# A change to a kernel

A Trainium2 kernel in Tile. Each change is traced through the code before it is run; then its result is given, and at the end why.

## The inputs

From the reference program:

~~~python
D_MODEL = 1024
BATCH = 1
SEQ = 512
DEPTH = 1
H_A = 8
DK_A = 64
DV_A = 64
W_A = H_A * DV_A
CONV_K = 4
CHUNK = 64
H_B = 8
DH_B = 64
W_B = H_B * DH_B
HI = 8
DI = 64
TOPK_MAX = 256
Q_BLOCK = 128
ROT_DIM = DH_B // 4
ROPE_THETA = 500000.0
D_FF = 2816
PLE_DIM = 256
EPS = 1e-6
MIX_SIZES = (W_A, W_A, W_A, W_A, H_A, H_A,
             W_B, W_B, W_B, HI * DI, DI, HI,
             D_MODEL, D_MODEL)
MIX_COLS = sum(MIX_SIZES)
kernel_name = "hybrid_gdn_dsa_macaron_layer"
_drawn_inputs = setup_inputs
def setup_inputs(seed: int = 0) -> dict:
    key = jax.random.key(seed)
    ks = iter(jax.random.split(key, 40))
    f32 = jnp.float32
    L, D = DEPTH, D_MODEL
    def nrm(shape, fan_in):
        return jax.random.normal(next(ks), shape, f32) * (fan_in ** -0.5)
    def gain(shape):
        return 1.0 + 0.02 * jax.random.normal(next(ks), shape, f32)
    x = jax.random.normal(next(ks), (BATCH, SEQ, D), f32)
    p = jax.random.normal(next(ks), (DEPTH, BATCH, SEQ, PLE_DIM), f32)
    a_log = jnp.log(jax.random.uniform(next(ks), (L, H_A), f32, 1.0, 16.0))
    dt = jnp.exp(jax.random.uniform(next(ks), (L, H_A), f32, math.log(0.001), math.log(0.1)))
    dt_bias = dt + jnp.log(-jnp.expm1(-dt))
    return {
        "x": x,
        "p": p,
        "ffn1_norm_pre": gain((L, D)),
        "ffn1_norm_post": gain((L, D)),
        "ffn1_w_in": nrm((L, D, 2 * D_FF), D),
        "ffn1_w_out": nrm((L, D_FF, D), D_FF),
        "mix_norm_pre": gain((L, D)),
        "mix_norm_post": gain((L, D)),
        "mix_w_in": nrm((L, D, MIX_COLS), D),
        "conv_w": nrm((L, CONV_K, 3 * W_A), CONV_K),
        "a_log": a_log,
        "dt_bias": dt_bias,
        "dn_norm_g": gain((L, DV_A)),
        "idx_k_norm_g": gain((L, DI)),
        "w_br_a": nrm((L, W_A, D), W_A),
        "w_br_b": nrm((L, W_B, D), W_B),
        "mix_w_out": nrm((L, D, D), D),
        "ffn2_norm_pre": gain((L, D)),
        "ffn2_norm_post": gain((L, D)),
        "ffn2_w_in": nrm((L, D, 2 * D_FF), D),
        "ffn2_w_out": nrm((L, D_FF, D), D_FF),
        "ple_norm_pre": gain((L, D)),
        "ple_norm_post": gain((L, D)),
        "ple_w_gate": nrm((L, D, D), D),
        "ple_w_proj": nrm((L, PLE_DIM, D), PLE_DIM),
    }
def setup_inputs(seed=0):
    import zlib
    import numpy as np
    out = dict(_drawn_inputs(seed))
    spreads = {}
    factors = {'ffn1_norm_post': 3.006,
     'mix_norm_post': 4.682,
     'dn_norm_g': 16.342,
     'idx_k_norm_g': 30.776,
     'ffn2_norm_pre': 22.813,
     'ffn2_norm_post': 35.961,
     'ple_norm_pre': 32.154,
     'ple_norm_post': 23.688}
    for name, (base, spread) in spreads.items():
        noise = np.random.default_rng([zlib.crc32(name.encode()), seed]).standard_normal(out[name].shape)
        drawn = base * np.exp(spread * noise) if base else spread * noise
        out[name] = __import__('jax').numpy.asarray(drawn.astype(out[name].dtype))
    for name, factor in factors.items():
        out[name] = (out[name] * factor).astype(out[name].dtype)
    return out
~~~

## The kernel

This version passes the check below. Parts that the changes do not touch are left out, as marked.

~~~python
from contextlib import ExitStack
import concourse.bass as bass
import concourse.tile as tile
from concourse import mybir
from concourse._compat import with_exitstack
F32 = mybir.dt.float32
F32R = mybir.dt.float32r
AF = mybir.ActivationFunctionType
ALU = mybir.AluOpType
AX = mybir.AxisListType
PSUM = bass.MemoryType.PSUM
DRAM = bass.MemoryType.DRAM
T = 512
D = 1024
KT = 8
FT = 22
EPS = 1e-6
BIG = 1e30
FILL = -3.3e38
TAKEN = -3.4e38
C_ID, C_G, C_TRI, C_CB, C_COS, C_SIN = 0, 128, 136, 264, 392, 424
C_N = 456
P_CONV, P_ALOG, P_DT, P_DN, P_IK = 0, 48, 56, 64, 128
P_N = 192
G_F1, G_MIX, G_F2, G_PLE = 0, 2, 4, 6
@with_exitstack
def layer_kernel(ctx, tc, x, pT, wf1, wo1, wfm, wsm, wtm, wbr, wout, wf2, wo2, wgate, wproj,
                 gains, consts, params, out, dbg=None):
    nc = tc.nc
    V, A, G, PE, SY = nc.vector, nc.scalar, nc.gpsimd, nc.tensor, nc.sync
    cp = ctx.enter_context(tc.tile_pool(name="cp", bufs=1))
    wp = ctx.enter_context(tc.tile_pool(name="wp", bufs=3))
    up = ctx.enter_context(tc.tile_pool(name="up", bufs=1))
    sp = ctx.enter_context(tc.tile_pool(name="sp", bufs=2))
    hp = ctx.enter_context(tc.tile_pool(name="hp", bufs=1))
    dp = ctx.enter_context(tc.tile_pool(name="dp", bufs=1, space=DRAM))
    pp_ = ctx.enter_context(tc.tile_pool(name="psum", bufs=4, space=PSUM))
    class Env:
        pass
    env = Env()
    def pool(name, side="left"):
        return tc.tile_pool(name=name, bufs=1, reuse_waits="tile", side=side)
    def mmp(name="mm"):
        return pp_.tile([128, 512], F32, name=name, tag="mm")
    def axp(name="ax"):
        return pp_.tile([128, 512], F32, name=name, tag="ax")
    def dump(name, ap):
        if dbg is not None and name in dbg:
            SY.dma_start(dbg[name], ap)
    cst = cp.tile([128, C_N], F32, name="cst")
    prm = cp.tile([128, P_N], F32, name="prm")
# ... lines 52 to 56 left out
    ones = cp.tile([128, 128], F32, name="ones")
    V.memset(ones, 1.0)
    mhalf = cp.tile([128, 32], F32, name="mhalf")
    V.memset(mhalf, -0.5)
    def rsqrt(out_, in_, n, inner=None):
        e = mhalf[:, :n]
        if inner:
            e = e.rearrange("p (a b) -> p a b", b=inner)
        G.tensor_tensor(out_, in_, e, op=ALU.pow)
    def gain_row(i):
        return bass.AP(tensor=gains.tensor, offset=gains.offset + i * D, ap=[[0, 128], [1, D]])
    def wchunk(src, n=1024, dst=None):
        raw = wp.tile([128, 1024], F32, name="raw", tag="raw", bufs=2)
        SY.dma_start(raw[:, :n], src)
        if dst is None:
            hi = wp.tile([128, 1024], F32R, name="whi", tag="whi", bufs=3)
            lo = wp.tile([128, 1024], F32R, name="wlo", tag="wlo", bufs=3)
        else:
            hi, lo = dst
        A.copy(hi[:, :n], raw[:, :n])
        V.tensor_sub(lo[:, :n], raw[:, :n], hi[:, :n].bitcast(F32))
        return hi, lo
    def mm3(ps, l, r, start, stop):
        PE.matmul(ps, l[0], r[0], start=start, stop=False)
        PE.matmul(ps, l[0], r[1], start=False, stop=False)
        PE.matmul(ps, l[1], r[0], start=False, stop=stop)
    def cols(pair, a, b):
        return pair[0][:, a:b], pair[1][:, a:b]
    def tr(dst, src, n=128):
        PE.transpose(dst, src, ident[:n, :n])
    SEG = (slice(0, 256), slice(256, 512))
    ALL = slice(0, T)
    def new_u():
        return (up.tile([128, KT, T], F32R, name="uhi"), up.tile([128, KT, T], F32R, name="ulo"))
    def u_at(u, k, n):
        return u[0][:, k, n], u[1][:, k, n]
    def inv_rms(ss, half):
        ms = sp.tile([128, 1], F32, name="ms", bufs=4)
        f = 4.0 if half else 1.0
        V.tensor_scalar(ms, ss, f / D, f * EPS, op0=ALU.mult, op1=ALU.add)
        r = sp.tile([128, 1], F32, name="rinv", bufs=4)
        rsqrt(r, ms, 1)
        return r
    def first_u(tt, h, u, t):
        hs = sp.tile([128, 1], F32, name="hs", bufs=4)
# ... lines 102 to 104 left out
        for j in range(2):
            pt = axp("put")
            for i in range(4):
                k = 4 * j + i
                tr(pt[:, i * 128:(i + 1) * 128], t[:, k * 128:(k + 1) * 128])
            for i in range(4):
                k = 4 * j + i
# ... lines 112 to 116 left out
    def make_u(tt, h, gn, u, t):
        hs = sp.tile([128, 1], F32, name="hs", bufs=4)
# ... lines 119 to 122 left out
        for j in range(2):
            pt = axp("put")
            for i in range(4):
                k = 4 * j + i
                tr(pt[:, i * 128:(i + 1) * 128], t[:, k * 128:(k + 1) * 128])
            pv = pt.rearrange("p (a b) -> p a b", b=128)
            ks = slice(4 * j, 4 * j + 4)
            A.copy(u[0][:, ks, tk], pv)
            V.tensor_sub(u[1][:, ks, tk], pv, u[0][:, ks, tk].bitcast(F32))
    def out_proj(nj, load, lhs, order1, order2, held, half, ys, gp, finish, evac=None, lead=0, held0=0):
        sums = [sp.tile([128, 2], F32, name=f"sums{tt}", bufs=1) for tt in range(4)]
        junk = env.tail.tile([128, T], F32, name="junk")
        def part(ps, tt, w, j, start, stop):
            tk = slice(tt * 128, tt * 128 + 128)
            for i in range(2):
                mm3(ps, lhs(2 * j + i, tk), cols(w, i * 512, i * 512 + 512), start and i == 0, stop and i == 1)
        def done(tt, ch, ps):
            c = slice(ch * 512, ch * 512 + 512)
            src = ps
            if evac is not None:
                src = evac(tt, c, ps)
            A.activation(junk, src, AF.Square, accum_out=sums[tt][:, ch:ch + 1])
            V.tensor_tensor(ys[tt][:, c], src, gp[:, c], op=ALU.mult)
        def close(tt):
            ss = sp.tile([128, 1], F32, name="ss", bufs=4)
            V.tensor_tensor(ss, sums[tt][:, 0:1], sums[tt][:, 1:2], op=ALU.add)
            finish(tt, inv_rms(ss, half))
        for ch, order in ((0, order1), (1, order2)):
# ... lines 151 to 170 left out
    def start_tiles(tiles, u):
        for si, n in enumerate(SEG):
            for i, (w, r, ev) in enumerate(tiles):
                ps = (mmp if si == 0 else axp)("p0")
                for k in range(KT):
                    mm3(ps[:r, n], cols(w, k * r, (k + 1) * r), u_at(u, k, n), k == 0, k == KT - 1)
                ev(n, ps)
    def sandwich_tail(h, ys, gn, u):
        def finish(tt, r):
            V.scalar_tensor_tensor(h[:, tt, :], ys[tt], r, h[:, tt, :], op0=ALU.mult, op1=ALU.add)
            make_u(tt, h, gn, u, ys[tt])
        return finish
    def start_weights(fp, wf, n, slots):
        for i in range(n):
            dst = None
            if i >= slots:
                c = 14 + 2 * (i - slots)
                dst = (fp.tile([128, 1024], F32R, name=f"xh{i}", tag=f"hid{c}"),
                       fp.tile([128, 1024], F32R, name=f"xl{i}", tag=f"hid{c + 1}"))
            yield wchunk(wf[i], dst=dst)
    def ffn(fp, wf, wo, h, u, gi, gn_i, first):
        env.tail = fp
        hid = [None] * FT
        g = {}
        def ev(f, part):
            def run(n, ps):
                if part == 0:
                    if f == 2 and len(first) == 6:
                        t = g[f] = fp.tile([128, T], F32, name="gt", tag="gt")
                    else:
                        t = g[f] = sp.tile([128, T], F32, name="gt", tag="t512", bufs=2)
                    A.activation(t[:, n], ps[:, n], AF.Silu)
                else:
                    t = g[f]
                    V.tensor_tensor(t[:, n], ps[:, n], t[:, n], op=ALU.mult)
                    A.copy(hid[f][:, 0, n], t[:, n])
                    V.tensor_sub(hid[f][:, 1, n], t[:, n], hid[f][:, 0, n].bitcast(F32))
            return run
        def hid_tile(f):
            return fp.tile([128, 2, T], F32R, name=f"hid{f}")
# ... lines 211 to 222 left out
        gp = fp.tile([128, D], F32, name="gp")
        gn = fp.tile([128, D], F32, name="gn")
        A.dma_start(gp, gain_row(gi))
        A.dma_start(gn, gain_row(gn_i))
        ys = [fp.tile([128, D], F32, name=f"ys{tt}") for tt in range(4)]
        u2 = new_u()
        def load(ch, j, a):
            dst = None
            if a is not None:
                dst = [fp.tile([128, 1024], F32R, name=f"xo{a}{i}", tag=f"hid{14 + 2 * a + i}") for i in range(2)]
            return wchunk(wo[ch, j], dst=dst)
# ... lines 234 to 237 left out
    hdram = dp.tile([128, 4, D], F32, name="hdram")
    gd = dp.tile([16, 128, T], F32, name="gd")
    ybd = dp.tile([128, KT, T], F32, name="ybd")
    dgd = dp.tile([4, 32, 32, 32], F32, name="dgd")
    zd = dp.tile([4, 32, 32, 32], F32, name="zd")
    rowd = dp.tile([2, 4, 8, 128], F32, name="rowd")
    h = hp.tile([128, 4, D], F32, name="h", tag="hz")
    with pool("f1") as fp:
        xt = [fp.tile([128, D], F32, name=f"ys{i}") for i in range(2)]
# ... lines 247 to 249 left out
        gn = fp.tile([128, D], F32, name="gn")
# ... lines 251 to 269 left out
    with pool("mx") as mx:
        mix_pool = ExitStack()
        mp = mix_pool.enter_context(pool("mixp"))
        sm = mp.tile([128, 4, 88], F32, name="sm")
        def fm_mm(ps, w):
            for k in range(KT):
                mm3(ps, cols(w, k * 128, (k + 1) * 128), u_at(u, k, ALL), k == 0, k == KT - 1)
        def conv_mm(j):
            w = wchunk(wfm[j])
            ps = mmp("pc")
            fm_mm(ps, w)
            y = sp.tile([128, T], F32, name="cy", tag="t512", bufs=2)
            cw = prm[:, P_CONV + 4 * j:P_CONV + 4 * j + 4]
            A.activation(y, ps, AF.Copy, scale=cw[:, 3:4])
            for i in (2, 1, 0):
                d = 3 - i
                V.scalar_tensor_tensor(y[:, d:], ps[:, :T - d], cw[:, i:i + 1], y[:, d:], op0=ALU.mult, op1=ALU.add)
            if j < 8:
                dst = (qT, kT)[j // 4][:, j % 4, :]
            else:
                dst = mx.tile([128, T], F32, name="vfm", tag="gst", bufs=3)
            A.activation(dst, y, AF.Silu)
            return dst
        def conv_tr(j, dst):
            pr = j % 4
            pt = axp("pct")
            for c in range(4):
                tr(pt[:, c * 128:c * 128 + 128], dst[:, c * 128:c * 128 + 128])
            pt = pt.rearrange("p (c h d) -> p c h d", h=2, d=64)
            hs = slice(2 * pr, 2 * pr + 2)
            def by_head(a):
                return a[:, :, hs][:, :, :, None].to_broadcast([128, 4, 2, 64])
            def tok(a):
                return a[:, :, pr * 128:pr * 128 + 128].rearrange("p c (h d) -> p c h d", d=64)
            if j < 8:
                sq = mx.tile([128, T], F32, name="sq", tag="grl", bufs=2).rearrange("p (c h d) -> p c h d", h=2, d=64)
                A.activation(sq, pt, AF.Square)
                V.tensor_reduce((ssq, ssk)[j // 4][:, :, hs], sq, axis=AX.X, op=ALU.add)
            if j >= 8:
                V.tensor_tensor(tok(vbt), pt, by_head(rkb), op=ALU.mult)
            elif j >= 4:
                V.tensor_tensor(tok(kd), pt, by_head(ex[:, 2]), op=ALU.mult)
        def gate_ev(j):
            t = mx.tile([128, T], F32, name="gst", bufs=3)
            def run(n, ps):
                A.activation(t[:, n], ps[:, n], AF.Tanh, scale=0.5)
                if n.stop == T:
                    SY.dma_start(gd[j], t)
            return run
        def gate_tile(j):
            w = wchunk(wfm[12 + j])
            pg = mmp("pg")
            fm_mm(pg, w)
            gate_ev(j)(ALL, pg)
        def gate_load(j):
            t = mx.tile([128, T], F32, name="grl", bufs=2)
            SY.dma_start(t, gd[j])
            return t
        def tm_mm(ps, tt, w):
            for k in range(KT):
                c = (k % 4) * 256
                mm3(ps, u_at(u, k, slice(tt * 128, tt * 128 + 128)), cols(w[k // 4], c, c + 256), k == 0, k == KT - 1)
        def tm_group(g, evac, after=None):
            for ch in range(2):
                w = [wchunk(wtm[4 * g + 2 * ch + i]) for i in range(2)]
                for tt in range(4):
                    ps = mmp("ptm")
                    tm_mm(ps[:, :256], tt, w)
                    evac(tt, slice(ch * 256, ch * 256 + 256), ps[:, :256])
                    if after is not None:
                        after()
        sx = [(mp if t in ("kT", "kd", "qT") else mx).tile([128, 2, 1024], F32R, name=f"sx{t}", tag=t)
              for t in ("kT", "kd", "qT", "oa", "ol")]
        sx = [(t[:, 0], t[:, 1]) for t in sx]
        smT = sp.tile([128, T], F32, name="smT", tag="t512", bufs=2)
        xqi = mp.tile([128, 4, T], F32, name="xqi", tag="vbt")
# ... lines 346 to 352 left out
        for si, n in enumerate(SEG):
            psum = (mmp if si == 0 else axp)
            def gate(j):
                ps = psum("p0")
                for k in range(KT):
                    mm3(ps[:, n], cols(w_g[j], k * 128, (k + 1) * 128), u_at(u, k, n), k == 0, k == KT - 1)
                gev[j](n, ps)
            def small():
                ps = psum("p0")
                for k in range(KT):
                    mm3(ps[:88, n], cols(w_s, k * 88, (k + 1) * 88), u_at(u, k, n), k == 0, k == KT - 1)
                A.copy(smT[:88, n], ps[:88, n])
            if si == 1:
                small()
# ... lines 367 to 383 left out
        qT = mp.tile([128, 4, T], F32, name="qT", tag="qT")
        pst = axp("psmt")
        for tt in range(4):
            tr(pst[:, tt * 88:(tt + 1) * 88], smT[:88, tt * 128:(tt + 1) * 128], 88)
        A.copy(sm, pst[:, 0:352].rearrange("p (t c) -> p t c", c=88))
        dump("sm", sm)
        def rope(x, hd):
            xv = x.rearrange("p t (h d) -> p t h d", d=64)
            a, b = xv[:, :, :, 0:8], xv[:, :, :, 8:16]
            cb = cos[:, :, None, :].to_broadcast([128, 4, hd, 8])
            sb = sin[:, :, None, :].to_broadcast([128, 4, hd, 8])
            t = [ap.tile([128, 4, hd, 8], F32, name=f"rp{i}", tag=f"rp{i}_{hd}", bufs=1) for i in range(4)]
            V.tensor_tensor(t[0], a, cb, op=ALU.mult)
            V.tensor_tensor(t[1], b, sb, op=ALU.mult)
            V.tensor_tensor(t[2], b, cb, op=ALU.mult)
            V.tensor_tensor(t[3], a, sb, op=ALU.mult)
            V.tensor_tensor(a, t[0], t[1], op=ALU.subtract)
            V.tensor_tensor(b, t[2], t[3], op=ALU.add)
        hz = hp.tile([128, 2, 4, T], F32, name="hz")
        qbT, kbT = hz[:, 0], hz[:, 1]
        ki = ap.tile([128, 4, 128], F32, name="ki")
        kiT = [ap.tile([128, T], F32R, name=f"kiT{i}") for i in range(2)]
        wq = ap.tile([128, 4, 8], F32, name="wq")
        V.tensor_scalar(wq, sm[:, :, 80:88], 8.0 ** -0.5, None, op0=ALU.mult)
        ks = sm[:, :, 16:80]
        ksq = ap.tile([128, 4, 64], F32, name="ksq", bufs=1)
        A.activation(ksq, ks, AF.Square)
        kss = sp.tile([128, 4], F32, name="kss", bufs=1)
        V.tensor_reduce(kss, ksq, axis=AX.X, op=ALU.add)
        V.tensor_scalar(kss, kss, 1.0 / 64, EPS, op0=ALU.mult, op1=ALU.add)
        rki = sp.tile([128, 4], F32, name="rki", bufs=1)
        rsqrt(rki, kss, 4)
        V.tensor_tensor(ki[:, :, 0:64], ks, rki[:, :, None].to_broadcast([128, 4, 64]), op=ALU.mult)
        V.tensor_tensor(ki[:, :, 0:64], ki[:, :, 0:64],
# ... lines 418 to 420 left out
        def tm_to_fm(src, dst):
            for pr in range(4):
                pt = axp("ptr")
                for tt in range(4):
                    tr(pt[:, tt * 128:(tt + 1) * 128], src[:, tt, pr * 128:(pr + 1) * 128])
                A.copy(dst[:, pr, :], pt)
        def group_rope(g, f, tag, dst, after=None):
            x = ap.tile([128, 4, T], F32, name=f"tm{g}", tag=tag)
            tm_group(g, lambda tt, c, ps: A.activation(x[:, tt, c], ps, AF.Copy, scale=f), after)
            rope(x, 8)
            tm_to_fm(x, dst)
        qiT = [mp.tile([128, 4, T], F32R, name=f"qi{i}", tag=t) for i, t in enumerate(("kT", "kd"))]
        qiT = [qiT[hd // 4][:, hd % 4, :] for hd in range(8)]
        rope(xqi, 8)
        for pr in range(4):
            pt = axp("pqi")
            for tt in range(4):
                tr(pt[:, tt * 128:(tt + 1) * 128], xqi[:, tt, pr * 128:(pr + 1) * 128])
            for i in range(2):
                q = qiT[2 * pr + i]
                own, other = slice(64 * i, 64 * i + 64), slice(64 - 64 * i, 128 - 64 * i)
                A.copy(q[own], pt[own])
                V.tensor_sub(q[other], pt[own], q[own].bitcast(F32))
        pki = axp("pki")
        for tt in range(4):
            tr(pki[:, tt * 128:(tt + 1) * 128], ki[:, tt, :])
        A.copy(kiT[0], pki)
        V.tensor_sub(kiT[1], pki, kiT[0].bitcast(F32))
        works = {}
        for tt in (3, 2, 1):
            S = 128 * (tt + 1)
            sc = tp.tile([128, S], F32, name=f"sc{tt}")
            for hd in range(8):
                pd = axp("pd")
                for i in range(2):
                    PE.matmul(pd[:, :S], qiT[hd][:, tt * 128:(tt + 1) * 128], kiT[i][:, :S], start=i == 0, stop=i == 1)
                rl = tp.tile([128, T], F32, name="rl", tag="at", bufs=3)
# ... lines 458 to 460 left out
                else:
                    V.scalar_tensor_tensor(sc, rl[:, :S], wq[:, tt, hd:hd + 1], sc,
                                           op0=ALU.mult, op1=ALU.add)
            G.affine_select(sc[:, S - 128:S], sc[:, S - 128:S], pattern=[[-1, 128]],
                            compare_op=ALU.is_ge, fill=FILL, base=0, channel_multiplier=1)
# ... lines 466 to 469 left out
        def drip(n):
            for _ in range(min(n, len(rounds))):
                tt, r = rounds.pop(0)
                sc = works[tt]
                m8 = sp.tile([128, 8], F32, name="m8", bufs=3)
                V.max(m8, sc)
                V.match_replace(sc, m8, sc, TAKEN)
                if r == 15:
                    V.tensor_scalar(sc, sc, TAKEN, BIG, op0=ALU.not_equal, op1=ALU.mult)
        def g32(name):
            return mp.tile([128, 4, 8], F32, name=name)
        def bc64(ap_):
            return ap_[:, :, None].to_broadcast([128, 8, 64])
        def v64(ap_):
            return ap_.rearrange("p (h d) -> p h d", d=64)
        xa, ax_, e, s_, s2, acc, g_, beta = [g32(n) for n in ("xa", "axx", "ee", "ss", "s2", "sacc", "gg", "beta")]
        V.tensor_tensor(xa, sm[:, :, 0:8], prm[:, None, P_DT:P_DT + 8].to_broadcast([128, 4, 8]), op=ALU.add)
        V.scalar_tensor_tensor(ax_, xa, -1.0, xa, op0=ALU.mult, op1=ALU.min)
        A.activation(e, ax_, AF.Exp)
        V.tensor_scalar(s_, e, 2.0, None, op0=ALU.add)
        V.reciprocal(s_, s_)
        V.tensor_tensor(s_, s_, e, op=ALU.mult)
        V.tensor_tensor(s2, s_, s_, op=ALU.mult)
        V.tensor_scalar(acc, s2, 1.0 / 17, 1.0 / 15, op0=ALU.mult, op1=ALU.add)
        for d in (13, 11, 9, 7, 5, 3, 1):
            V.tensor_tensor(acc, acc, s2, op=ALU.mult)
            V.tensor_scalar(acc, acc, 1.0 / d, None, op0=ALU.add)
        V.scalar_tensor_tensor(acc, acc, 2.0, s_, op0=ALU.mult, op1=ALU.mult)
        V.scalar_tensor_tensor(acc, xa, 0.0, acc, op0=ALU.max, op1=ALU.add)
        eal = mp.tile([128, 8], F32, name="eal")
        A.activation(eal, prm[:, P_ALOG:P_ALOG + 8], AF.Exp)
        V.scalar_tensor_tensor(g_, acc, -1.0, eal[:, None, :].to_broadcast([128, 4, 8]),
                               op0=ALU.mult, op1=ALU.mult)
        A.activation(beta, sm[:, :, 8:16], AF.Exp, scale=-1.0)
        V.tensor_scalar(beta, beta, 1.0, None, op0=ALU.add)
        V.reciprocal(beta, beta)
        pgc = axp("pgc")
        PE.matmul(pgc[:, 0:32], tri, g_.rearrange("p a b -> p (a b)"), start=True, stop=True)
        PE.matmul(pgc[:, 32:64], ones, g_.rearrange("p a b -> p (a b)"), start=True, stop=True)
        gcs = mp.tile([128, 3, 4, 8], F32, name="gcs")
        A.copy(gcs[:, 0], pgc[:, 0:32].rearrange("p (a b) -> p a b", b=8))
        A.copy(gcs[:, 1], pgc[:, 32:64].rearrange("p (a b) -> p a b", b=8))
        V.tensor_tensor(gcs[:, 2], gcs[:, 1], gcs[:, 0], op=ALU.subtract)
        ex = mp.tile([128, 3, 4, 8], F32, name="ex")
        A.activation(ex, gcs, AF.Exp)
        ngc = g32("ngc")
        V.tensor_scalar(ngc, gcs[:, 0], -1.0, None, op0=ALU.mult)
        dump("gg", g_)
        group_rope(1, -0.125, "tmC", qbT, lambda: drip(1))
        group_rope(2, 1.0, "tmA", kbT, lambda: drip(1))
        vb = tp.tile([128, 4, T], F32, name="vb")
        tm_group(3, lambda tt, c, ps: A.activation(vb[:, tt, c], ps, AF.Copy), lambda: drip(1))
        dsa_pool.close()
        for j in [11,12]:
            gate_tile(j)
            drip(4)
        kT = mp.tile([128, 4, T], F32, name="kT")
        kd = mp.tile([128, 4, T], F32, name="kd")
        ssq, ssk, rq, rk, s8, s82, rkb, sbt = [g32(n) for n in ("ssq", "ssk", "rq", "rk", "s8", "s82", "rkb", "sbt")]
        rows = mp.tile([128, 2, 4, 8], F32, name="rows")
        vbt = mp.tile([128, 4, T], F32, name="vbt")
        gp = gdn_pool.enter_context(pool("gdn"))
        BT = gp.tile([128, 32, 128], F32, name="BT")
        KQs = gp.tile([128, 32, 128], F32, name="KQs")
        def chunk_blocks():
            for c in range(4):
                tk = slice(c * 128, c * 128 + 128)
                us = slice(8 * c, 8 * c + 8)
                kbr = mx.tile([128, 4, 128], F32, name="kbr", tag="grl", bufs=2)
                for hh in range(2):
                    SY.dma_start(kbr[64 * hh:64 * hh + 64], rowd[1, c, hh::2][None].to_broadcast([64, 4, 128]))
                V.tensor_tensor(kbr, kT[:, :, tk], kbr, op=ALU.mult)
                for h4 in range(2):
                    DT = tp.tile([128, 4, 128], F32, name="DT", tag="at", bufs=3)
                    SY.dma_start(DT, rowd[0, c, 4 * h4:4 * h4 + 4][None].to_broadcast([128, 4, 128]))
                    G.affine_select(DT, DT, pattern=[[0, 4], [1, 128]], compare_op=ALU.is_ge, fill=-BIG,
                                    base=0, channel_multiplier=-1)
                    V.tensor_tensor(DT, DT, gcs[:, 0, c, 4 * h4:4 * h4 + 4][:, :, None].to_broadcast([128, 4, 128]),
                                    op=ALU.subtract)
                    A.activation(DT, DT, AF.Exp)
                    pA = [mmp("pA") for _ in range(2)]
                    for i2 in range(2):
                        pr = 2 * h4 + i2
                        for hh in range(2):
                            hb = slice(64 * hh, 64 * hh + 64)
                            PE.matmul(pA[hh][:, i2 * 128:i2 * 128 + 128], kT[hb, pr, tk], kbr[hb, pr, :],
                                      start=True, stop=True)
                            PE.matmul(pA[hh][:, 256 + i2 * 128:384 + i2 * 128], kT[hb, pr, tk], qT[hb, pr, tk],
                                      start=True, stop=True)
                    for hh in range(2):
                        u0 = 8 * c + 4 * h4 + hh
                        d2 = DT[:, hh::2, :]
                        for dst, o in ((BT, 0), (KQs, 256)):
                            V.tensor_tensor(dst[:, u0:u0 + 3:2, :], pA[hh][:, o:o + 256].rearrange("p (a b) -> p a b", b=128),
                                            d2, op=ALU.mult)
                    yield
                for b in range(4):
                    bs = slice(32 * b, 32 * b + 32)
                    SY.dma_start(dgd[b, us].rearrange("u j i -> j u i"), BT[bs, us, bs])
        blocks = chunk_blocks()
        ztmp = gp.tile([128, 256], F32, name="ztmp")
        late = []
        for j in list(range(4, 8)) + list(range(4)) + list(range(8, 12)):
            drip(1)
            late.append((j, conv_mm(j)))
            if j != 4:
                conv_tr(*late.pop(0))
            if j == 0:
                V.tensor_scalar(ssk, ssk, EPS, None, op0=ALU.add)
                rsqrt(rk, ssk, 32, 8)
            if j == 2:
                tc.keep_in_program_order(V.tensor_tensor(rkb, rk, beta, op=ALU.mult))
                V.tensor_copy(rows[:, 0], gcs[:, 0])
                V.tensor_tensor(rows[:, 1], rkb, rk, op=ALU.mult)
                V.scalar_tensor_tensor(sbt, rows[:, 1], -1.0, ex[:, 0], op0=ALU.mult, op1=ALU.mult)
                prow = axp("prow")
                tr(prow[:64, 0:128], rows.rearrange("p s a b -> p (s a b)"))
                rowT = mp.tile([128, 128], F32, name="rowT")
                A.copy(rowT[:64], prow[:64, 0:128])
                SY.dma_start(rowd.rearrange("s a b t -> (s a b) t"), rowT[:64])
            if j >= 10:
                next(blocks)
            if j == 8:
                V.tensor_scalar(ssq, ssq, EPS, None, op0=ALU.add)
                rsqrt(rq, ssq, 32, 8)
            if j == 10:
                tc.keep_in_program_order(V.tensor_scalar(s8, rq, 0.125, None, op0=ALU.mult))
                V.tensor_tensor(s82, s8, s8, op=ALU.mult)
        drip(99)
        for j in [13,14,15]:
            gate_tile(j)
            next(blocks)
        obt = mx.tile([128, 4, T], F32, name="obt", tag="oa")
        units = [(tt, 2 * p + i) for p in range(4) for tt in (3, 0, 2, 1) for i in range(2)]
        ats, pts, pos, rss = {}, {}, {}, {}
        def att_soft(i):
            tt, hd = units[i]
            S = 128 * (tt + 1)
            b, pr = 64 * (hd % 2), hd // 2
            pa = axp("pat")
            PE.matmul(pa[:, :S], qbT[b:b + 64, pr, tt * 128:tt * 128 + 128], kbT[b:b + 64, pr, :S],
                      start=True, stop=True)
            at = tp.tile([128, T], F32, name="at", bufs=3)
            nm = sp.tile([128, 1], F32, name="nm", bufs=4)
            V.tensor_tensor_reduce(at[:, :S], pa[:, :S], bias[tt], 1.0, BIG, ALU.add, ALU.min, nm)
            sm1 = sp.tile([128, 1], F32, name="sm1", bufs=4)
            A.activation(at[:, :S], at[:, :S], AF.Exp, bias=nm, scale=-1.0, accum_out=sm1)
            rs = sp.tile([128, 1], F32, name="rs", bufs=6)
            V.reciprocal(rs, sm1)
            ats[i] = at
            rss[i] = rs
        def att_tr(i):
            tt, hd = units[i]
            S = 128 * (tt + 1)
            at = ats.pop(i)
            ppt = axp("ppt")
            for s_ in range(tt + 1):
                tr(ppt[:, s_ * 128:(s_ + 1) * 128], at[:, s_ * 128:(s_ + 1) * 128])
            pt = tp.tile([128, T], F32, name="pt", bufs=2)
            (A.copy if hd % 4 else V.tensor_copy)(pt[:, :S], ppt[:, :S])
            pts[i] = pt
        def att_pv(i):
            tt, hd = units[i]
            if hd % 2 == 0:
                pos[0] = mmp("pob")
            po, pt = pos[0], pts.pop(i)
            c = slice(64 * (hd % 2), 64 * (hd % 2) + 64)
            for s_ in range(tt + 1):
                PE.matmul(po[:, c], pt[:, s_ * 128:(s_ + 1) * 128], vb[:, s_, hd * 64:(hd + 1) * 64],
                          start=s_ == 0, stop=s_ == tt)
            A.activation(obt[:, tt, hd * 64:hd * 64 + 64], po[:, c], AF.Copy, scale=rss.pop(i))
        def solve():
            dz = mx.tile([128, 2, 32, 32], F32, name="dz", tag="ol")
            Dg, Zt = dz[:, 0], dz[:, 1]
            SY.dma_start(Dg, dgd.rearrange("b u j i -> (b u) j i"))
            V.memset(Zt, 0.0)
            V.memset(Zt.rearrange("p a b -> p (a b)")[:, 0:1024:33], 1.0)
            for j in range(31):
                n, m = j + 1, 31 - j
                tv = ztmp[:, 0:n * m].rearrange("p (a b) -> p a b", b=m)
                V.tensor_tensor(tv, Zt[:, 0:n, j:j + 1].to_broadcast([128, n, m]),
                                Dg[:, j:j + 1, j + 1:32].to_broadcast([128, n, m]), op=ALU.mult)
                V.tensor_tensor(Zt[:, 0:n, j + 1:32], Zt[:, 0:n, j + 1:32], tv, op=ALU.subtract)
            SY.dma_start(zd.rearrange("b u c i -> (b u) c i"), Zt)
            ZC, XC, Z = Dg, Zt, BT
            for b in range(4):
                SY.dma_start(ZC[32 * b:32 * b + 32], zd[b].rearrange("u c i -> c u i"))
            for b in range(4):
                bs = slice(32 * b, 32 * b + 32)
                SY.dma_start(Z[bs, :, bs], zd[b].rearrange("u c i -> c u i"))
            V.transpose(XC.rearrange("p a b -> p (a b)"), ZC.rearrange("p a b -> p (a b)"))
            return ZC, XC, Z
        for i in range(len(units) + 3):
            if i < len(units):
                att_soft(i)
            if i in (2, 4, 6):
                next(blocks, None)
            if i == 7:
                for _ in blocks:
                    pass
                ZC, XC, Z = solve()
            if i == 1:
                conv_tr(*late.pop())
            if 0 <= i - 2 < len(units):
                att_tr(i - 2)
            if 0 <= i - 3 < len(units):
                att_pv(i - 3)
        ob = hp.tile([128, 2, 4, T], F32R, name="ob", tag="hz")
        ob_hi, ob_lo = ob[:, 0], ob[:, 1]
        for tt in range(4):
            tk = slice(tt * 128, tt * 128 + 128)
            pt = axp("pobt")
            for pr in range(4):
                tr(pt[:, pr * 128:pr * 128 + 128], obt[:, tt, pr * 128:pr * 128 + 128])
            pt = pt.rearrange("p (a b) -> p a b", b=128)
            A.activation(ob_hi[:, :, tk], pt, AF.Copy, scale=0.5)
            V.scalar_tensor_tensor(ob_lo[:, :, tk], pt, 0.5, ob_hi[:, :, tk].bitcast(F32), op0=ALU.mult, op1=ALU.subtract)
        att_pool.close()
        gp2 = gdn_pool.enter_context(pool("gdn2", "right"))
        def g2(name, shape=(128, T)):
            return gp2.tile(list(shape), F32, name=name, tag="g2", bufs=7)
        def y_b(m2):
            wb = wchunk(wbr[m2])
            for mi in range(2):
                m = 2 * m2 + mi
                py = mmp("pyb")
                for k in range(4):
                    c = mi * 512 + k * 128
                    mm3(py, cols(wb, c, c + 128), (ob_hi[:, k, :], ob_lo[:, k, :]), k == 0, k == 3)
                t = gate_load(8 + m)
                y = mx.tile([128, T], F32, name="yb", tag="gst", bufs=3)
                V.scalar_tensor_tensor(y, t, 1.0, py, op0=ALU.add, op1=ALU.mult)
                SY.dma_start(ybd[:, m, :], y)
        oah = mx.tile([128, 4, 4, 128], F32R, name="oah", tag="oa")
        zs = gp2.tile([128, 4, T], F32, name="zs")
        zs = [zs[:, tt] for tt in range(4)]
        for m2 in range(1):
            y_b(m2)
        tm_group(4, lambda tt, c_, ps: A.activation(zs[tt][:, c_], ps, AF.Silu))
        for tt in range(4):
            G.tensor_tensor(v64(zs[tt]), v64(zs[tt]),
                            prm[:, None, P_DN:P_DN + 64].to_broadcast([128, 8, 64]), op=ALU.mult)
        Sb = [sp.tile([128, 4, 128], F32, name=f"S{i}", tag="t512", bufs=2) for i in range(2)]
# ... lines 713 to 715 left out
        def levels(c):
            us = slice(8 * c, 8 * c + 8)
            pw = axp("pw")
            for i in range(8):
                u_ = 8 * c + i
                for p0 in (0, 64):
                    PE.matmul(pw[p0 + 32:p0 + 64, i * 32:i * 32 + 32], BT[p0:p0 + 32, u_, p0 + 32:p0 + 64],
                              XC[p0:p0 + 32, u_, :], start=True, stop=True, tile_position=(p0, p0 + 32))
            yield
            WN = g2("WN", (128, 2, 8, 32))
            W, NX = WN[:, 0], WN[:, 1]
            for p0 in (32, 96):
                A.copy(W[p0:p0 + 32], pw[p0:p0 + 32, 0:256].rearrange("p (a b) -> p a b", b=32))
            pdx = axp("pdx")
            for i in range(8):
                u_ = 8 * c + i
                for p0 in (32, 96):
                    PE.matmul(pdx[p0:p0 + 32, i * 32:i * 32 + 32], ZC[p0:p0 + 32, u_, :], W[p0:p0 + 32, i, :],
                              start=True, stop=True, tile_position=(p0, p0))
            yield
            XW = g2("XW", (128, 8, 64))
            X11 = XW[0:64]
            V.memset(X11[0:32, :, 32:64], 0.0)
            V.tensor_copy(X11[0:32, :, 0:32], XC[0:32, us, :])
            V.tensor_copy(X11[32:64, :, 32:64], XC[32:64, us, :])
            V.tensor_scalar(X11[32:64, :, 0:32], pdx[32:64, 0:256].rearrange("p (a b) -> p a b", b=32), -1.0, None, op0=ALU.mult)
            A.mul(NX[96:128], pdx[96:128, 0:256].rearrange("p (a b) -> p a b", b=32), -1.0)
            A.mul(NX[32:64], pdx[32:64, 0:256].rearrange("p (a b) -> p a b", b=32), -1.0)
            for p0 in (96, 32):
                V.transpose(Z[p0 - 32:p0, us, p0:p0 + 32], NX[p0:p0 + 32])
            pw2 = axp("pw2")
            for i in range(8):
                PE.matmul(pw2[64:128, i * 64:i * 64 + 64], BT[0:64, 8 * c + i, 64:128], X11[:, i, :],
                          start=True, stop=True, tile_position=(0, 64))
            yield
            W2 = XW
            A.copy(W2[64:128], pw2[64:128].rearrange("p (a b) -> p a b", b=64))
            pdz = axp("pdz")
            for i in range(8):
                PE.matmul(pdz[0:64, i * 64:i * 64 + 64], W2[64:128, i, :], Z[64:128, 8 * c + i, 64:128],
                          start=True, stop=True, tile_position=(64, 0))
            V.tensor_scalar(Z[0:64, us, 64:128], pdz[0:64].rearrange("p (a b) -> p a b", b=64), -1.0, None, op0=ALU.mult)
        def chain(c):
            tk = slice(c * 128, c * 128 + 128)
            S0, S1 = Sb[c % 2], Sb[(c + 1) % 2]
            KQ = KQs[:, 8 * c:8 * c + 8]
            if c > 0:
                pP = axp("pP")
                for pr in range(4):
                    PE.matmul(pP[:, pr * 128:pr * 128 + 128], kT[:, pr, tk], S0[:, pr, :], start=True, stop=True)
                rhs = g2("rhs")
                V.tensor_tensor(v64(rhs), v64(pP), bc64(sbt[:, c, :]), op=ALU.mult)
                V.tensor_tensor(rhs, rhs, vbt[:, c, :], op=ALU.add)
                finish_b(c - 1)
            else:
                rhs = vbt[:, 0, :]
            pvn = axp("pvn")
            for hd in range(8):
                hc = slice(hd * 64, hd * 64 + 64)
                m = PE.matmul(pvn[:, hc], Z[:, 8 * c + hd, :], rhs[:, hc], start=True, stop=True)
                if hd == 7:
                    marks.append(m)
            vn = g2("vn")
            A.copy(vn, pvn)
            if c < 3:
                pS = axp("pS")
                for pr in range(4):
                    cc = slice(pr * 128, pr * 128 + 128)
                    PE.matmul(pS[:, cc], kd[:, c, cc], vn[:, cc], start=True, stop=True)
                for hh in range(2):
                    hb = slice(64 * hh, 64 * hh + 64)
                    V.tensor_tensor(S1[hb, :, hb], S0[hb, :, hb],
                                    ex[hb, 1, c, hh::2][:, :, None].to_broadcast([64, 4, 64]), op=ALU.mult)
                    V.tensor_tensor(S1[hb, :, hb], S1[hb, :, hb],
                                    pS.rearrange("p (a b) -> p a b", b=128)[hb, :, hb], op=ALU.add)
            o = g2("o")
            if c > 0:
                pQ = axp("pQ")
                for pr in range(4):
                    PE.matmul(pQ[:, pr * 128:pr * 128 + 128], qT[:, pr, tk], S0[:, pr, :], start=True, stop=True)
                V.tensor_tensor(v64(o), v64(pQ), bc64(ex[:, 0, c, :]), op=ALU.mult)
            po = axp("po")
            for hd in range(8):
                hc = slice(hd * 64, hd * 64 + 64)
                PE.matmul(po[:, hc], KQ[:, hd, :], vn[:, hc], start=True, stop=True)
            if c > 0:
                V.tensor_tensor(o, o, po, op=ALU.add)
            else:
                A.copy(o, po)
            if c > 0:
                finish_c(c - 1)
            osq = g2("osq")
            A.activation(osq, o, AF.Square)
            fa = sp.tile([128, 8], F32, name="fa", bufs=2)
            V.tensor_reduce(fa, v64(osq), axis=AX.X, op=ALU.add)
            V.scalar_tensor_tensor(fa, fa, 1.0 / 64, s82[:, c, :], op0=ALU.mult, op1=ALU.mult)
            V.tensor_scalar(fa, fa, EPS, None, op0=ALU.add)
            rsqrt(fa, fa, 8)
            os_[c] = o, fa
        def finish_b(c):
            o, fa = os_[c]
            tc.keep_in_program_order(V.tensor_tensor(fa, fa, s8[:, c, :], op=ALU.mult))
            V.tensor_tensor(v64(o), v64(o), bc64(fa), op=ALU.mult)
            V.tensor_tensor(o, o, zs[c], op=ALU.mult)
        def finish_c(c):
            o, _ = os_[c]
            pot = axp("pot")
            for pr in range(4):
                t = PE.transpose(pot[:, pr * 128:pr * 128 + 128], o[:, pr * 128:pr * 128 + 128], ident)
                if pr == 0:
                    tc.keep_in_program_order(t)
            pot = pot.rearrange("p (a b) -> p a b", b=128)
            A.activation(oah[:, c], pot, AF.Copy, scale=0.5)
            V.scalar_tensor_tensor(oal[:, c], pot, 0.5, oah[:, c].bitcast(F32), op0=ALU.mult, op1=ALU.subtract)
        steps = [levels(c) for c in range(4)]
        for _ in range(4):
            for g in steps:
                next(g, None)
        oal = mx.tile([128, 4, 4, 128], F32R, name="oal", tag="ol")
        for c in range(4):
# ... lines 836 to 840 left out
        for i, j in enumerate(["y","y","y",0,1,2,3,4,5,6,7]):
            with (tc.issue_after(marks[pin[i]].ins) if i in pin else ExitStack()):
                if j == "y":
                    y_b(next(ym))
                else:
                    gate_tile(j)
        gdn_pool.close()
        mix_pool.close()
        with pool("tail") as tl:
            env.tail = tl
            mgh = tl.tile([128, KT, T], F32R, name="mgh")
            mgl = tl.tile([128, KT, T], F32R, name="mgl")
            gpt = tl.tile([128, D], F32, name="gp")
            gnt = tl.tile([128, D], F32, name="gn")
            ys = [tl.tile([128, D], F32, name=f"ys{tt}") for tt in range(2)]
            ys += [tl.tile([128, D], F32, name=f"ys{tt}") for tt in range(2, 4)]
            h = hp.tile([128, 4, D], F32, name="h2", tag="hz")
            for tt in range(4):
                SY.dma_start(h[:, tt, :], hdram[:, tt, :])
            for m2 in range(4):
                wb = wchunk(wbr[4 + m2])
                for mi in range(2):
# ... lines 863 to 868 left out
                    ybm = mx.tile([128, T], F32, name="ybm", tag="gst", bufs=3)
# ... lines 870 to 878 left out
            xo = {0: [tl.tile([128, 1024], F32R, name=f"xo{i}") for i in range(2)],
                  1: [tl.tile([128, 1024], F32R, name=f"xp{i}") for i in range(2)],
                  2: [tl.tile([128, 1024], F32R, name=f"xq{i}") for i in range(2)]}
# ... lines 882 to 891 left out
    def proj_mm(w, psum):
        out_ = []
        for tt in range(4):
            ps = psum("pj")
            tk = slice(tt * 128, tt * 128 + 128)
            for k in range(2):
                mm3(ps, (pt_[0][:, k, tk], pt_[1][:, k, tk]), cols(w, k * 512, k * 512 + 512), k == 0, k == 1)
            out_.append(ps)
        return out_
    pj = [proj_mm(wpj[0], mmp), proj_mm(wpj[1], axp)]
    with pool("pl") as pp:
        env.tail = pp
        wg = [(pp.tile([128, 1024], F32R, name=f"wgh{i}"), pp.tile([128, 1024], F32R, name=f"wgl{i}"))
              for i in range(6)]
        gp = pp.tile([128, D], F32, name="gp")
        A.dma_start(gp, gain_row(G_PLE + 1))
        proj = [pp.tile([128, D], F32, name=f"pj{tt}") for tt in range(4)]
        ys = [pp.tile([128, D], F32, name=f"ys{tt}") for tt in range(4)]
# ... lines 910 to 912 left out
        def load(ch, j, a):
            return wchunk(wgate[ch, j], dst=wg[j] if ch == 0 else wg[2 + j] if j >= 2 else None)
        def sig_mul(tt, c, ps):
            A.activation(ys[tt][:, c], ps, AF.Tanh, scale=0.5)
            V.scalar_tensor_tensor(proj[tt][:, c], ys[tt][:, c], 1.0, proj[tt][:, c], op0=ALU.add, op1=ALU.mult)
            return proj[tt][:, c]
        def finish(tt, r):
            for c in (slice(0, 512), slice(512, 1024)):
                V.scalar_tensor_tensor(h[:, tt, c], ys[tt][:, c], r, h[:, tt, c], op0=ALU.mult, op1=ALU.add)
                SY.dma_start(out[tt][:, c], h[:, tt, c])
        out_proj(4, load, lambda k, tk: u_at(u, k, tk), list(range(4)), list(range(4)), 4, False, ys, gp, finish,
                 evac=sig_mul, lead=2)
_G = ["ffn1_norm_pre", "ffn1_norm_post", "mix_norm_pre", "mix_norm_post",
      "ffn2_norm_pre", "ffn2_norm_post", "ple_norm_pre", "ple_norm_post"]
_ARGS = ["x", "pT", "wf1", "wo1", "wfm", "wsm", "wtm", "wbr", "wout", "wf2", "wo2", "wgate", "wproj",
# ... lines 928 to 936 left out
    def fm(w):
        k, n = w.shape
        return w.reshape(k // 128, 128, n // 128, 128).transpose(2, 1, 0, 3).reshape(n // 128, 128, k)
    def ffn_in(w):
        g, u = fm(w[:, :2816]), fm(w[:, 2816:])
        return np.stack([g, u], axis=1).reshape(44, 128, 1024)
    out = {}
    def tm(w):
        k, n = w.shape
        return w.reshape(k // 256, 2, 128, 2, 512).transpose(3, 0, 2, 1, 4).reshape(2, k // 256, 128, 1024)
# ... lines 947 to 983 left out
def kernel(**inputs):
    import numpy as np
    import concourse.bacc as bacc
    from concourse.bass_utils import run_bass_kernel_spmd
    nc = bacc.Bacc("TRN2", target_bir_lowering=False, num_devices=1)
    arrays = _layout(**inputs)
    args = [nc.dram_tensor(n, arrays[n].shape, F32, kind="ExternalInput").ap() for n in _ARGS]
    args.append(nc.dram_tensor("out", (4, 128, 1024), F32, kind="ExternalOutput").ap())
    with tile.TileContext(nc, schedule_with_timeline_sim=True) as tc:
        layer_kernel(tc, *args)
    r = run_bass_kernel_spmd(nc, [arrays], core_ids=[0])
    return np.asarray(r.results[0]["out"]).reshape(1, 512, 1024)
~~~

## The check

Each version is built for the chip and then run in the instruction-level simulator with its race detector on. The run must end, and the outputs must be finite and agree with the reference within bounds. A version can fail by a data race, a semaphore race, a deadlock, NaN or inf, wrong values, a read of memory that it has not written, or a refusal by the build. The simulator fills memory that was never written with NaN and refuses most reads of bytes that still belong to an earlier tile. Tile gives a tile its slot at its first write; tiles of one tag take their slots in the order in which the code first writes them, while other ready work may be reordered; a deadlock over slots is found when the kernel is built.

## Change 1, to the kernel above

~~~diff
--- before.py
+++ after.py
@@ -23,6 +23,10 @@
 P_CONV, P_ALOG, P_DT, P_DN, P_IK = 0, 48, 56, 64, 128
 P_N = 192
 G_F1, G_MIX, G_F2, G_PLE = 0, 2, 4, 6
+ORDER = """
+g11 d4 g12 d4 c4 c5 c6 c7 c0 c1 c2 c3 c8 c9 c10 b1 c11 b1 d99 g13 b1 g14 b1 g15 b1
+a2 t0 a1 b1 a2 b1 a2 b1 s0 a99
+"""
 @with_exitstack
 def layer_kernel(ctx, tc, x, pT, wf1, wo1, wfm, wsm, wtm, wbr, wout, wf2, wo2, wgate, wproj,
                  gains, consts, params, out, dbg=None):
@@ -520,9 +524,6 @@
         vb = tp.tile([128, 4, T], F32, name="vb")
         tm_group(3, lambda tt, c, ps: A.activation(vb[:, tt, c], ps, AF.Copy), lambda: drip(1))
         dsa_pool.close()
-        for j in [11,12]:
-            gate_tile(j)
-            drip(4)
         kT = mp.tile([128, 4, T], F32, name="kT")
         kd = mp.tile([128, 4, T], F32, name="kd")
         ssq, ssk, rq, rk, s8, s82, rkb, sbt = [g32(n) for n in ("ssq", "ssk", "rq", "rk", "s8", "s82", "rkb", "sbt")]
@@ -568,37 +569,6 @@
                     SY.dma_start(dgd[b, us].rearrange("u j i -> j u i"), BT[bs, us, bs])
         blocks = chunk_blocks()
         ztmp = gp.tile([128, 256], F32, name="ztmp")
-        late = []
-        for j in list(range(4, 8)) + list(range(4)) + list(range(8, 12)):
-            drip(1)
-            late.append((j, conv_mm(j)))
-            if j != 4:
-                conv_tr(*late.pop(0))
-            if j == 0:
-                V.tensor_scalar(ssk, ssk, EPS, None, op0=ALU.add)
-                rsqrt(rk, ssk, 32, 8)
-            if j == 2:
-                tc.keep_in_program_order(V.tensor_tensor(rkb, rk, beta, op=ALU.mult))
-                V.tensor_copy(rows[:, 0], gcs[:, 0])
-                V.tensor_tensor(rows[:, 1], rkb, rk, op=ALU.mult)
-                V.scalar_tensor_tensor(sbt, rows[:, 1], -1.0, ex[:, 0], op0=ALU.mult, op1=ALU.mult)
-                prow = axp("prow")
-                tr(prow[:64, 0:128], rows.rearrange("p s a b -> p (s a b)"))
-                rowT = mp.tile([128, 128], F32, name="rowT")
-                A.copy(rowT[:64], prow[:64, 0:128])
-                SY.dma_start(rowd.rearrange("s a b t -> (s a b) t"), rowT[:64])
-            if j >= 10:
-                next(blocks)
-            if j == 8:
-                V.tensor_scalar(ssq, ssq, EPS, None, op0=ALU.add)
-                rsqrt(rq, ssq, 32, 8)
-            if j == 10:
-                tc.keep_in_program_order(V.tensor_scalar(s8, rq, 0.125, None, op0=ALU.mult))
-                V.tensor_tensor(s82, s8, s8, op=ALU.mult)
-        drip(99)
-        for j in [13,14,15]:
-            gate_tile(j)
-            next(blocks)
         obt = mx.tile([128, 4, T], F32, name="obt", tag="oa")
         units = [(tt, 2 * p + i) for p in range(4) for tt in (3, 0, 2, 1) for i in range(2)]
         ats, pts, pos, rss = {}, {}, {}, {}
@@ -659,21 +629,49 @@
                 SY.dma_start(Z[bs, :, bs], zd[b].rearrange("u c i -> c u i"))
             V.transpose(XC.rearrange("p a b -> p (a b)"), ZC.rearrange("p a b -> p (a b)"))
             return ZC, XC, Z
-        for i in range(len(units) + 3):
-            if i < len(units):
-                att_soft(i)
-            if i in (2, 4, 6):
-                next(blocks, None)
-            if i == 7:
-                for _ in blocks:
-                    pass
-                ZC, XC, Z = solve()
-            if i == 1:
-                conv_tr(*late.pop())
-            if 0 <= i - 2 < len(units):
-                att_tr(i - 2)
-            if 0 <= i - 3 < len(units):
-                att_pv(i - 3)
+        late = []
+        def conv(j):
+            drip(1)
+            late.append((j, conv_mm(j)))
+            if j != 4:
+                conv_tr(*late.pop(0))
+            if j == 0:
+                V.tensor_scalar(ssk, ssk, EPS, None, op0=ALU.add)
+                rsqrt(rk, ssk, 32, 8)
+            if j == 2:
+                tc.keep_in_program_order(V.tensor_tensor(rkb, rk, beta, op=ALU.mult))
+                V.tensor_copy(rows[:, 0], gcs[:, 0])
+                V.tensor_tensor(rows[:, 1], rkb, rk, op=ALU.mult)
+                V.scalar_tensor_tensor(sbt, rows[:, 1], -1.0, ex[:, 0], op0=ALU.mult, op1=ALU.mult)
+                prow = axp("prow")
+                tr(prow[:64, 0:128], rows.rearrange("p s a b -> p (s a b)"))
+                rowT = mp.tile([128, 128], F32, name="rowT")
+                A.copy(rowT[:64], prow[:64, 0:128])
+                SY.dma_start(rowd.rearrange("s a b t -> (s a b) t"), rowT[:64])
+            if j == 8:
+                V.tensor_scalar(ssq, ssq, EPS, None, op0=ALU.add)
+                rsqrt(rq, ssq, 32, 8)
+            if j == 10:
+                tc.keep_in_program_order(V.tensor_scalar(s8, rq, 0.125, None, op0=ALU.mult))
+                V.tensor_tensor(s82, s8, s8, op=ALU.mult)
+        def attention():
+            for i in range(len(units) + 3):
+                if i < len(units):
+                    att_soft(i)
+                if 0 <= i - 2 < len(units):
+                    att_tr(i - 2)
+                if 0 <= i - 3 < len(units):
+                    att_pv(i - 3)
+                yield
+        att_steps, sol = attention(), []
+        def att(n):
+            for _ in range(n):
+                next(att_steps, None)
+        run = {"c": conv, "g": gate_tile, "a": att, "d": drip, "b": lambda n: [next(blocks, None) for _ in range(n)],
+               "t": lambda n: conv_tr(*late.pop()), "s": lambda n: sol.extend(solve())}
+        for step in ORDER.split():
+            run[step[0]](int(step[1:]))
+        ZC, XC, Z = sol
         ob = hp.tile([128, 2, 4, T], F32R, name="ob", tag="hz")
         ob_hi, ob_lo = ob[:, 0], ob[:, 1]
         for tt in range(4):
~~~

### Trace

1. The diff, hunk by hunk.
 - Hunk 1 adds the module string `ORDER`, a list of steps such as `g11`, `c4`, `b1`, `a2`.
 - Hunk 2 removes the loop that ran gates 11 and 12 with `drip(4)`. It touches tags raw/whi/wlo, the PSUM tag mm, tag gst and DRAM `gd`.
 - Hunk 3 removes the conv loop, `drip(99)`, and gates 13 to 15 with their `next(blocks)`. It touches `qT`, `kT`, `kd`, `vbt`, `ssq`, `ssk`, `rk`, `rowd`, `BT`, `KQs` and `dgd`.
 - Hunk 4 removes the attention loop, which held three `next(blocks, None)`, an exhausting `for _ in blocks`, `solve()` and `conv_tr(*late.pop())`. It adds `conv`, `attention`, `att`, `run`, an interpreter loop and `ZC, XC, Z = sol`.

2. Do the gates that moved below the tile() calls break a slot or a name? `g11 d4 g12 d4` now follows `kT = mp.tile(...)` and `gp = gdn_pool.enter_context(pool("gdn"))`. A tile takes its slot at its first write, and none of those tiles is written before `c4`. The gates read `u`, use `mmp("pg")` and write gst, in the same sequence as before: g11, g12, then the convs. `dsa_pool.close()` still precedes them. Nothing changes in the first-write order.

3. Parsing. `run[step[0]](int(step[1:]))` gives `g11` -> `gate_tile(11)`, `d99` -> `drip(99)`, `t0` -> `conv_tr(*late.pop())` and `s0` -> `sol.extend(solve())`. `solve` returns three objects, so `ZC, XC, Z = sol` unpacks. The new name `run` does not disturb `gate_ev`, whose `run` is local. `att_steps` is assigned before the first `a` step. No key is missing.

4. Convs by hand.
 - First trip `c4`: `drip(1)`, then `late=[(4, vT)]`, with no transpose.
 - `c5`: `late` holds 4 and 5, and 4 is popped and transposed.
 - Middle trip `c2`: the tail of `conv` writes `rkb`, `rows`, `sbt` and `rowd`, after `rk` came from `c0`.
 - `c8`: `conv_tr(3)` completes `ssq` for q before `rsqrt(rq, ssq, 32, 8)`.
 - Last trip `c11`: 10 is transposed and 11 stays in `late`. `t0` pops it later.

 The k transposes need `ex[:, 2]` and the v transposes need `rkb`, which exists from `c2`, before `c9` transposes 8. These dependencies are intact.

5. At `c10`, the old code called `next(blocks)` before computing `s8`; the new one computes `s8` and `s82` first and then runs `b1`. Does a block read either? `chunk_blocks` reads `rowd`, `kT`, `qT`, `gcs` and `kbr`. It reads neither. The `keep_in_program_order` call still follows the rsqrt on GpSimd, and Tile's tracked dependency on `rq` covers the data. Closed.

6. Attention steps by hand. `a2` runs i=0 and 1, and `t0` then does conv_tr(11), as before at i=1. `a1` runs i=2: soft(2), tr(0). `a2` runs i=3 and 4, the next `a2` runs i=5 and 6, then `s0`, and `a99` runs the remaining 28 of 35 steps. In the old code i=2 called the block between soft and transpose; now the block follows. Can tag at (bufs=3) deadlock? After i=2, at(0) has been read by `att_tr(0)`, while at(1) and at(2) are live. A block then writes `DT` into the slot of at(0), whose reader is already emitted. soft(3) may then take the slot of at(1), whose reader `att_tr(1)` comes after soft(3) in code. Counting slots as if they went round in order: at0=s0, at1=s1, at2=s2, DT=s0, at3=s1. Counted so, the write of at3 waits for tr(1), which follows it only in code.

7. Is that wait a cycle? tr(1) is on TensorE and needs only at1 and a PSUM slot of tag ax. The PSUM order in code is pat(3), ppt(1). The VectorE read of pat(3) writes at3 and may wait for tr(1), while tr(1) needs a slot for ppt(1) after pat(3). Tag ax has 4 slots; pat(2) and ppt(0) finish by themselves, so ppt(1) obtains one. The old order had DT between soft(2) and tr(0), and then soft(3) could meet the same at1 slot with the same need. The dependency graph gains no loop here: TensorE does pat(3), then transposes at1, and VectorE then continues. At i=4 and 6 the pattern repeats one slot onward. Closed as far as printed tags show.

8. How many times is the generator `blocks` advanced? `chunk_blocks` has one `yield`, inside `for h4 in range(2)`, inside `for c in range(4)`: 8 yields. After the two h4 trips of a chunk comes `for b in range(4): SY.dma_start(dgd[b, us]..., BT[bs, us, bs])`. So the dgd stores of chunk c are emitted on the call that follows its second yield:
 - call 1 stops at c=0, h4=0, and call 2 at c=0, h4=1;
 - call 3 stores dgd for units 0:8, then stops at c=1, h4=0;
 - call 5 stores 8:16, and call 7 stores 16:24;
 - call 8 stops at c=3, h4=1;
 - call 9 would store 24:32 and end.

9. The old count was j=10 and j=11 (2), gates 13 to 15 (3), i=2, 4, 6 (3), making 8. At i=7, `for _ in blocks: pass` was call 9 and emitted the last stores before `solve()`. The new string has `b1` after c10, c11, g13, g14, g15, then after a1, a2, a2, which is also 8. No ninth follows: the next token is `s0`, then `a99`, and `att` never touches `blocks`. The four stores to `dgd[b, 24:32]` are never issued.

10. Does any other line write those bytes? `dgd = dp.tile([4, 32, 32, 32], ...)` is written only in `chunk_blocks` as printed. Of the omitted lines, lines 713 to 715 and 836 to 840 come after `solve()` in code and cannot supply an earlier read.

11. The reader: `SY.dma_start(Dg, dgd.rearrange("b u j i -> (b u) j i"))` takes all 128 (b, u) rows. Rows 24 to 31 of each group of 32 are unwritten, 32 rows in all, each 1024 fp32 values, 4 KiB. No earlier tile owns that DRAM memory, so the bytes hold the NaN fill. `tv = Zt * Dg[...]` at j=0 spreads NaN into `Zt`, then `zd`, then `XC` and `Z` for units 24 to 31, and `chain(3)` would carry it into tokens 384 to 511. NaN arithmetic is thus the consequence; the read of never-written DRAM comes first.

12. Other places, briefly. The BT values for c=3 are written by call 8, before the `Z` stores in `solve` overwrite the diagonal blocks, and Tile orders those accesses. The stores of chunks 0 to 2 are tracked against the load. PSUM writers and tags are unchanged.

13. Forecast. The missing ninth advance is certain on every schedule, since the stores are simply not in the program. Nothing found earlier in the build or run stops the kernel. The first failure is the load in `solve()` reading a quarter of `dgd` that was never written, with NaN afterwards as the alternative way it could be reported.

Verdict before the run: it reads memory that it has not written, or goes out of bounds (chance of passing: 3 in 100).

### Result

The version produced NaN or inf.

~~~text
NonfiniteError: dgd_84 has 32768 nan elements, 25%
~~~

## Trying a fix

Steps 8 to 11 found this fault. `dgd_84` is the DRAM tile `dgd`; 32768 elements are its 32 rows of 1024, 25% of 131072. The ninth advance of `blocks`, absent from `ORDER`, must come before `s0`. The dispatcher's other printed steps need no such mending.

~~~diff
--- before.py
+++ after.py
@@ -26,5 +26,5 @@
 ORDER = """
 g11 d4 g12 d4 c4 c5 c6 c7 c0 c1 c2 c3 c8 c9 c10 b1 c11 b1 d99 g13 b1 g14 b1 g15 b1
-a2 t0 a1 b1 a2 b1 a2 b1 s0 a99
+a2 t0 a1 b1 a2 b1 a2 b2 s0 a99
 """
 @with_exitstack
~~~

`b2` makes calls 8 and 9: the last h4 trip, then the four stores to `dgd[b, 24:32]`, after which `next(blocks, None)` ends quietly. `solve()` then loads 128 written rows. Call 9 allocates no tile, so the slot order of tags at, grl and mm is unchanged. The failing version was already built and reached the load. What remains is a later fault hidden by the NaN, such as a race in the rearranged attention steps, which seems unlikely. Chance of passing: 94 in 100.

The patched version passed the check.

The run confirms that the ninth advance was what the check lacked; it was not made on a chip. The patch cures the fault: `b2` issues chunk 3's stores before `s0`. It gives up no part of the change, and the attention steps keep the order that `ORDER` gave them. The lambda for `s` could instead drain `blocks` before calling `solve()`, which would not depend on a hand count.

## Why change 1 failed

The deciding rule comes from the code and from the check: a generator runs what stands after its last yield only when it is advanced once more, and memory that nothing wrote is NaN. Before the change `for _ in blocks: pass`, just ahead of `solve()`, gave that last advance whatever the earlier count was.

A chip would be harmed: by the code, no instruction fills that quarter. `Z` for units 24 to 31, used by `chain(3)`, would be built from whatever the DRAM held (not run).

The trace in hindsight. The forecast named the right fault and place, but its verdict gave the wrong class: the check reported NaN in `dgd`, which step 13 had kept only as the alternative way it could be reported. Steps 8, 9 and 11 hold and decide the case.

Step 4 is false in "`late=[(4, vT)]`": for j=4, `(qT, kT)[j // 4][:, j % 4, :]` is `kT[:, 0, :]`. This has no effect on the finding. Step 7 is false in "the pattern repeats one slot onward": by step 6's own way of counting, at4 takes s2, the next `DT` takes s0 again and at5 takes s1, so the same slots recur. The argument about the wait is the same either way.

Step 11's spread of NaN through `Zt`, `zd` and `Z` follows from the code, but the message names only `dgd_84`, so the stop came likely at the load of `dgd`. The result settles step 10's doubt: nothing else wrote those bytes before the read. Step 7's closure over omitted tags is supported by the patched version getting through the build and the run with the attention steps in the same order. The patched version lacks the fault, and the trace named no second one.

To carry over. When a loop that drains a generator is replaced by a hand-written list of advances, count the yields and add one for any code after the last yield, then check that this final resume comes before the first read of what that code stores.
